# A change to a kernel

A Trainium2 kernel in raw Bass. Each change is traced through the code before it is run; then its result is given, and at the end why.

## The inputs

From the reference program:

~~~python
D_MODEL = 1024
BATCH = 1
SEQ = 1024
DEPTH = 2
DEC_BATCH = 8
DEC_SEQ = 8
PAST_LEN = 2048
PAGE_SIZE = 128
N_A_LAYERS = DEPTH // 2
N_B_LAYERS = DEPTH - N_A_LAYERS
A_HEADS = 8
A_DQK = D_MODEL // 16
A_DV = D_MODEL // A_HEADS
A_CHUNK = 64
A_F_BIAS_LO = 3.0
A_F_BIAS_HI = 6.0
B_HEADS = 8
B_D_NOPE = 128
B_D_ROPE = 64
B_D_V = 128
B_KV_RANK = D_MODEL // 4
B_Q_RANK = D_MODEL // 2
Q_BLOCK = 128
ROPE_THETA = 10000.0
ATTN_SCALE = (B_D_NOPE + B_D_ROPE) ** -0.5
N_EXPERTS = 16
N_GROUPS = 4
EXPERTS_PER_GROUP = N_EXPERTS // N_GROUPS
TOP_K = 2
D_EXPERT = D_MODEL // 2
MOE_BLOCK = 128
ALPHA = (2 * DEPTH) ** 0.25
BETA = (8 * DEPTH) ** -0.25
EPS = 1e-6
kernel_name = 'yoco_mlstm_mla_grouped_moe_decoder_step'
f32 = jnp.float32
~~~

The reference program's inputs, by name, type and shape:

~~~text
x_prompt: float32 [1, 1024, 1024]
x_sample: float32 [8, 8, 1024]
cache_latent: float32 [160, 128, 256]
cache_krope: float32 [160, 128, 64]
page_table: int32 [8, 16]
state_C: float32 [1, 8, 8, 64, 128]
state_n: float32 [1, 8, 8, 64]
state_m: float32 [1, 8, 8]
c_prompt: float32 [1, 1024]
c_sample: float32 [8, 1024]
ada_w: float32 [2, 1024, 6144]
ada_b: float32 [2, 6144]
ln_g: float32 [2, 2, 1024]
ln_b: float32 [2, 2, 1024]
a_w_in: float32 [1, 1024, 3088]
a_b_gates: float32 [1, 16]
a_norm_g: float32 [1, 1024]
a_w_out: float32 [1, 1024, 1024]
b_w_kv_a: float32 [1024, 320]
b_kv_norm_g: float32 [256]
b_w_uk: float32 [256, 8, 128]
b_w_uv: float32 [256, 8, 128]
b_w_dq: float32 [1, 1024, 512]
b_q_norm_g: float32 [1, 512]
b_w_uq: float32 [1, 512, 1536]
b_w_o: float32 [1, 1024, 1024]
router_w: float32 [1024, 16]
router_b: float32 [16]
e_w_gate: float32 [2, 16, 1024, 512]
e_w_up: float32 [2, 16, 1024, 512]
e_w_down: float32 [2, 16, 512, 1024]
~~~

## The kernel

This version passes the check below. Parts that the changes do not touch are left out, as marked.

~~~python
from contextlib import ExitStack
import math
import numpy as np
import concourse.bass as bass
from concourse import mybir
F32 = mybir.dt.float32
F32R = mybir.dt.float32r
I32 = mybir.dt.int32
ALU = mybir.AluOpType
ACT = mybir.ActivationFunctionType
AX = mybir.AxisListType.X
P = 128
D = 1024
KD = D // P
HALF = 512
SEQ = 1024
BATCHES, STEPS = 8, 8
NSAMP = BATCHES * STEPS
N = SEQ + NSAMP
PT = SEQ // P
TILES = PT + 1
# ... lines 22 to 27 left out
GATES = 2 * H
KVR, ROPE, QR = 256, 64, 512
# ... lines 30 to 34 left out
E, GROUPS, PER = 16, 4, 4
FE = 512
FT = FE // P
SLOTS = (2 * N + E * (P - 1)) // P
TABLE = SLOTS + 3
# ... lines 40 to 42 left out
NEG = -1.0e30
# ... lines 44 to 48 left out
def load_mods(eng, g, dst, layer, which, sample, sem):
    at = (layer * 6 + which) * D
    if not sample:
        eng.dma_start(dst[:, :], g.mods[0:1, at:at + D].broadcast_to([P, D])).then_inc(sem, 16)
    else:
        for b in range(BATCHES):
            src = g.mods[1 + b:2 + b, at:at + D].broadcast_to([STEPS, D])
            eng.dma_start(dst[b * STEPS:(b + 1) * STEPS, :], src).then_inc(sem, 16)
def stage_front(nc, g):
# ... lines 58 to 60 left out
    with nc.cleanup_on_exit(), ExitStack() as ctx:
        def sb(n, s, d=F32):
            return ctx.enter_context(nc.sbuf_tensor(f"in_{n}", s, d))
        def sem(n):
            return nc.alloc_semaphore(f"in_{n}")
# ... lines 66 to 83 left out
        cT, ex, sc = sb("c", [P, KD * 9]), sb("c_exp", [P, KD * 9]), sb("c_silu", [P, KD * 9])
        aout, ab = moved[:, 0:HALF], moved[:, HALF:D]
        psT = ctx.enter_context(nc.psum_tensor("in_psT", [P, KD, P], F32))
        ps = ctx.enter_context(nc.psum_tensor("in_ps", [P, 3, HALF], F32))
        psG = ctx.enter_context(nc.psum_tensor("in_psG", [P, 2, HALF], F32))
# ... lines 89 to 109 left out
        CS, NC = STEPS, PT + BATCHES
        at = [g.x_at + 6 * D * 4, mods_at]
        ends = (g.x_at + TILES * D * 4, mods_at + 4 * D * 4)
        def place(n, shape, where):
# ... lines 114 to 119 left out
        wide = place("gate_wide", [H, 4, P], 1)
# ... lines 121 to 152 left out
        def _(sp):
# ... lines 154 to 182 left out
            def spread(dst, src):
                sp.dma_start(dst[0:PT].rearrange("t h s -> h t s"), chunks(src)[0]).then_inc(s_gst, 16)
                sp.dma_start(dst[PT:TILES, :, 0:NSAMP].rearrange("t h s -> (t h) s"), src[:, SEQ:N]).then_inc(s_gst, 16)
# ... lines 186 to 239 left out
        def lower(v, c, i, par):
            v.wait_ge(s_hi, KD * c + i * 2 + par + 1)
            at = (slice(None), c % 2, bass.ds(i * 2 + par, 1), slice(None))
            nc.vector.tensor_tensor(wl[at].rearrange("p o n -> p (o n)"), raw[:, par, :],
                                    wh[at].rearrange("p o n -> p (o n)").bitcast(F32), ALU.subtract).then_inc(s_lo, 1)
        @block.vector
        def _(v):
# ... lines 247 to 257 left out
            nc.vector.tensor_tensor(sc[:], cT[:], ex[:], ALU.mult).then_inc(s_silu, 1)
            def modulate(t):
# ... lines 260 to 264 left out
                else:
                    x = whole_at(PT).rearrange("p k (b t) -> p k b t", b=BATCHES)
                    shape = [P, KD, BATCHES, STEPS]
# ... lines 268 to 272 left out
            def lower_h(t):
                v.wait_ge(s_hh, t + 1)
                nc.vector.tensor_tensor(lower_at(t), whole_at(t), upper_at(t).bitcast(F32), ALU.subtract).then_inc(s_hl, 1)
# ... lines 276 to 286 left out
            def lower_first(k):
                v.wait_ge(s_hi, k + 1)
                nc.vector.tensor_tensor(wl[:, 0, k, :], w0[:, k, :], wh[:, 0, k, :].bitcast(F32),
                                        ALU.subtract).then_inc(s_lo, 1)
# ... lines 291 to 325 left out
            def gate_parts():
# ... lines 327 to 338 left out
                V.tensor_tensor(gabs[:], mn[:], gabs[:], ALU.subtract).then_inc(s_gabs, 1)
# ... lines 340 to 342 left out
            def gate_logf():
                v.wait_ge(s_ln, 1)
                V.tensor_tensor(lf[:], mn[:], gabs[:], ALU.subtract).then_inc(s_lf, 1)
            def sums_out():
# ... lines 347 to 352 left out
                V.tensor_tensor(g.u[:], g.gates[:, :, 0:H], btok[:], ALU.subtract).then_inc(s_u, 1)
# ... lines 354 to 389 left out
            def before(part):
                lo, n = ((0, P), (PT, CS))[part]
# ... lines 392 to 483 left out
        def _(pe):
# ... lines 485 to 521 left out
            def product(dst, t, n, high, low, first=False):
                for k in range(KD):
# ... lines 524 to 527 left out
                    up, lw = hh[:, k, t * P:t * P + n], hl[:, k, t * P:t * P + n]
# ... lines 529 to 551 left out
            def gate_product(z):
                cols = slice(z * HALF, min((z + 1) * HALF, N))
                dst = psG[0:2 * GATES, z % 2, 0:cols.stop - cols.start]
                if z == 2:
                    pe.wait_ge(s_ge, 1)
                for k in range(KD):
                    up, lw = (hh[:, k, cols], hl[:, k, cols]) if z < 2 else (hS[:, k, 0:NSAMP], hS[:, k, NSAMP:])
# ... lines 559 to 584 left out
            def turn_back():
# ... lines 586 to 592 left out
                T.matmul(psG[:, 1, 0:H * NC], g.ones[0:H, :], decd[:], start=True, stop=True).then_inc(s_back, 1)
# ... lines 594 to 617 left out
        def _(act):
# ... lines 619 to 624 left out
            def constants():
                act.dma_start(g.tri[:], g.const["tri"]).then_inc(s_tri, 16)
# ... lines 627 to 630 left out
                act.dma_start(g.h2[N:N + 1, :], room[0:1, 0:D]).then_inc(s_const, 16)
# ... lines 632 to 715 left out
def stage_mlstm(nc, g):
    ORDER = (0, PT) + tuple(range(1, PT))
    LAST = len(ORDER) - 1
    S = ORDER.index(PT)
    with nc.cleanup_on_exit(), ExitStack() as ctx:
        def sb(n, s, d=F32):
            return ctx.enter_context(nc.sbuf_tensor(f"m_{n}", s, d))
        def sem(n):
            return nc.alloc_semaphore(f"m_{n}")
# ... lines 725 to 740 left out
        psY = ctx.enter_context(nc.psum_tensor("m_psY", [P, 4, P], F32))
# ... lines 742 to 776 left out
        def _(sp):
            def rows(i, dst, src, sems):
                t, s, sample = at(i)
                if not sample:
                    sp.dma_start(dst(slice(0, P)), src(slice(t * P, t * P + P))).then_inc(sems[s], 16)
# ... lines 782 to 947 left out
        def _(po):
# ... lines 949 to 952 left out
            def keys(i):
# ... lines 954 to 959 left out
                G.tensor_tensor(by_head(kw[:, s, :]), by_head(qk[:, s, HALF:D]),
                                kfac[:, t, :].unsqueeze(2).broadcast_to([P, H, DK]), ALU.mult).then_inc(s_kw, 1)
            def queries(i):
# ... lines 963 to 965 left out
                if sample:
                    po.wait_ge(s_qk[s], loads(i))
                    G.tensor_tensor(by_head(qsT[:, s, :, :].rearrange("p a t -> p (a t)")), by_head(qk[:, s, 0:HALF]),
                                    g.factors[:, 0, t, :].unsqueeze(2).broadcast_to([P, H, DK]), ALU.mult).then_inc(s_qs, 1)
# ... lines 970 to 1012 left out
            G.tensor_tensor(Mb[:, S % 2, :, 0:NSAMP], Mb[:, S % 2, :, 0:NSAMP],
                            g.lmask[:].unsqueeze(1).broadcast_to([P, H, NSAMP]), ALU.subtract).then_inc(s_smask, 1)
# ... lines 1015 to 1026 left out
        def _(act):
# ... lines 1028 to 1036 left out
            def exponentials(i):
# ... lines 1038 to 1043 left out
                for h in range(H):
                    dst = sixteen(ex[:, s, h, :]) if sample else ex[:, s, h, :]
# ... lines 1046 to 1070 left out
            def keep_y(i, a):
                t, s, sample = at(i)
                act.wait_ge(s_Y, 2 * i + a + 1)
                if sample:
                    A.copy(g.mixT[:, 4 * a:4 * a + 4, SEQ:N].rearrange("p k (a b) -> p k a b", b=16),
                           psY[:].rearrange("p k (a b) -> p k a b", b=32)[:, :, :, 0:16]).then_inc(s_Yc, 1)
                else:
                    A.copy(g.mixT[:, 4 * a:4 * a + 4, t * P:(t + 1) * P], psY[:]).then_inc(s_Yc, 1)
# ... lines 1079 to 1111 left out
        def _(v):
# ... lines 1113 to 1127 left out
            def weigh(i):
                s = i % 2
                v.wait_ge(s_sel, i + 1)
                v.wait_ge(s_S, i + 1)
                for b in range(2):
                    V.tensor_tensor(ex[:, s, b:H:2, :], ex[:, s, b:H:2, :],
                                    psT[:, b, :].rearrange("p (h s) -> p h s", h=4), ALU.mult)
                v.drain()
                v.sem_inc(s_P, 1)
# ... lines 1137 to 1200 left out
def stage_out_proj(nc, g, layer, weight, x_prompt, x_sample, norm=None):
    with nc.cleanup_on_exit(), ExitStack() as ctx:
        def sb(n, s, d=F32):
            return ctx.enter_context(nc.sbuf_tensor(f"o{layer}_{n}", s, d))
        def sem(n):
            return nc.alloc_semaphore(f"o{layer}_{n}")
# ... lines 1207 to 1221 left out
        ps = ctx.enter_context(nc.psum_tensor(f"o{layer}_ps", [P, 2, D], F32))
# ... lines 1223 to 1227 left out
        s_hi, s_lo, s_ld, s_gate, s_rw, s_ng, s_mh, s_ml, s_Y, s_read, s_var, s_sd, s_h2, s_T, s_hT, s_R, s_done = (
            sem(x) for x in ("w_upper", "w_lower", "side_loaded", "gate_loaded", "router_loaded", "norm_loaded", "mix_upper",
# ... lines 1230 to 1236 left out
        PARTS = ((0, 1), (1, 4), (4, PT))
        @block.sync
        def _(sp):
            def again(j):
                lo, hi = PARTS[j]
# ... lines 1242 to 1245 left out
            for k in range(KD):
                if k >= 6:
                    sp.wait_ge(s_lo, k - 5)
                sp.dma_start(land[k], weight[k * P:(k + 1) * P, :]).then_inc(s_w[k], 16)
            load_mods(sp, g, gate, layer, GATE1, False, s_gate)
            again(0)
            sp.dma_start(lg[:], g.ln_g[2 * layer:2 * layer + 1, :].broadcast_to([P, D])).then_inc(s_ld, 16)
            sp.dma_start(lb[:], g.ln_b[2 * layer:2 * layer + 1, :].broadcast_to([P, D])).then_inc(s_ld, 16)
# ... lines 1254 to 1256 left out
            sp.dma_start(rw[:, :, 0:E], g.router_w.rearrange("(k p) e -> p k e", p=P)).then_inc(s_rw, 16)
# ... lines 1258 to 1270 left out
        def _(pe):
            T = nc.tensor
            def project(t, ks):
# ... lines 1274 to 1278 left out
                for k in ks:
                    if t == 0:
                        pe.wait_ge(s_lo, k + 1)
                    up, lw = mh[:, par, k, 0:n], ml[:, par, k, 0:n]
                    for c in range(2):
                        dst, cols = ps[0:n, par, c * HALF:(c + 1) * HALF], slice(c * HALF, (c + 1) * HALF)
# ... lines 1285 to 1308 left out
            def fold_logits(t):
# ... lines 1310 to 1315 left out
                T.matmul(psL[0:n, 0:E], parts[:, 0:n], fold[:], start=True, stop=True).then_inc(s_L, 1)
# ... lines 1317 to 1331 left out
        def _(act):
# ... lines 1333 to 1348 left out
            def logits_out(t):
                n = rows_of(t)
                act.wait_ge(s_L, t + 1)
                S.copy(g.logits[0:n, t, :], psL[0:n, 0:E]).then_inc(s_done, 1)
# ... lines 1353 to 1383 left out
        def _(v):
# ... lines 1385 to 1389 left out
            V.tensor_tensor(fold[:], g.ident[:, 0:E], g.ident[:, 32:32 + E], ALU.add)
            for j in (2, 3):
                v.drain()
                V.tensor_tensor(fold[:], fold[:], g.ident[:, 32 * j:32 * j + E], ALU.add)
            v.drain()
            v.sem_inc(s_fold, 1)
            def lower(t):
                n, par = rows_of(t), t % 2
                v.wait_ge(s_mh, t + 1)
                V.tensor_tensor(ml[:, par, :, 0:n], g.mixT[:, :, t * P:t * P + n], mh[:, par, :, 0:n].bitcast(F32),
                                ALU.subtract).then_inc(s_ml, 1)
            def normalise(t):
# ... lines 1402 to 1421 left out
                V.tensor_scalar(z[0:n, :], z[0:n, :], mv[0:n, 0:1], sd[0:n, 0:1], ALU.subtract, ALU.mult)
# ... lines 1423 to 1438 left out
            for k in range(KD):
                v.wait_ge(s_hi, k + 1)
                if norm is not None:
                    V.scalar_tensor_tensor(out=wl[:, k, :], in0=land[k], scalar=ng[:, k:k + 1],
                                           in1=wh[:, k, :].bitcast(F32), op0=ALU.mult, op1=ALU.subtract).then_inc(s_lo, 1)
                else:
                    V.tensor_tensor(wl[:, k, :], land[k], wh[:, k, :].bitcast(F32), ALU.subtract).then_inc(s_lo, 1)
            lower(1)
            v.wait_ge(s_gate, 16)
            for t in range(PT):
                normalise(t)
                if t == 0:
                    v.wait_ge(s_ld, 64)
# ... lines 1452 to 1466 left out
def stage_experts(nc, g, layer):
    with nc.cleanup_on_exit(), ExitStack() as ctx:
        def sb(n, s, d=F32):
            return ctx.enter_context(nc.sbuf_tensor(f"e{layer}_{n}", s, d))
        def sem(n):
            return nc.alloc_semaphore(f"e{layer}_{n}")
# ... lines 1473 to 1479 left out
        tokens, tok = sb("tokens", [P, SLOTS], I32), sb("tok", [P, 1], I32)
# ... lines 1481 to 1486 left out
        psG = ctx.enter_context(nc.psum_tensor(f"e{layer}_psG", [P, 2, FE], F32))
        psH = ctx.enter_context(nc.psum_tensor(f"e{layer}_psH", [P, FT, P], F32))
        psY = ctx.enter_context(nc.psum_tensor(f"e{layer}_psY", [P, 2, HALF], F32))
        s_raw = [sem(f"weights_loaded{z}") for z in range(3)]
        s_hi = [sem(f"upper_parts{z}") for z in range(3)]
        s_lo = [sem(f"lower_parts{z}") for z in range(3)]
        s_used = [sem(f"weights_used{z}") for z in range(3)]
        s_tok, s_ask, s_x, s_xt, s_xh, s_xl, s_xu = (sem(n) for n in (
# ... lines 1495 to 1502 stand in the diff
        def scratch(n, shape, d=F32):
            t = nc.alloc_sbuf_tensor_at(f"e{layer}_{n}", shape, d, offset=at[0])
            at[0] += -(-math.prod(shape[1:]) * 4 // 32) * 32
            return t
# ... lines 1507 to 1520 stand in the diff
        full = scratch("full", [P, TABLE, E])
        slotf, fresh, taken = (scratch(n, [P, TABLE]) for n in ("slot_float", "fresh", "taken"))
        assert at[0] <= routing_at + 2 * UNIT * 4
# ... lines 1524 to 1529 stand in the diff
                with eng.If(used > b + 1):
                    body(b)
                with eng.Else():
                    eng.sem_inc(s_end, 1)
        @block.sync
        def _(sp):
# ... lines 1536 to 1539 left out
            def load(z, b):
                with sp.If(table(sp, g.slot_fresh, b) > 0):
                    e = table(sp, g.slot_expert, b) + layer * E
# ... lines 1543 to 1548 left out
            sp.dma_start(rb[:], g.router_b.broadcast_to([P, E])).then_inc(s_ld, 16)
            sp.dma_start(counts[:], g.const["counts"]).then_inc(s_ld, 16)
            for z in range(3):
                fetch(z, layer * E)
            sp.wait_ge(s_tab, 1)
# ... lines 1554 to 1561 left out
            if layer == 0:
                used = table(sp, g.slots_used, 0)
                with sp.Fori(0, SLOTS) as b:
                    with sp.If(used > b):
                        sp.sem_inc(s_fill, 16)
                    with sp.Else():
                        sp.dma_start(g.yrows[bass.ds(b * P, P), :], g.h2[0:P, :]).then_inc(s_fill, 16)
                    sp.drain()
                sp.wait_ge(s_fill, 16 * SLOTS)
        @block.gpsimd
        def _(po):
            def gather(rows):
                nc.gpsimd.indirect_dma_start(xg[:], None, g.h2, bass.IndirectOffsetOnAxis(rows, axis=0)
                                             ).then_inc(s_x, 16)
            po.wait_ge(s_tok, 1)
            gather(tokens[:, 0:1])
            po.wait_ge(s_tab, 1)
            def slot(b):
                po.wait_ge(s_x, 16 * b + 16)
                nc.gpsimd.tensor_copy(tok[:], tokens[:, bass.ds(b + 1, 1)])
                po.drain()
                po.wait_ge(s_xt, b + 1)
                po.sem_inc(s_ask, 1)
                gather(tok[:])
            slots(po, slot)
        @block.tensor
        def _(pe):
# ... lines 1589 to 1611 left out
            def up(b):
# ... lines 1613 to 1619 left out
            def turn_hidden(b):
                pe.wait_ge(s_hid, b + 2)
                for f in range(FT):
                    mm = T.transpose(psH[:, f, :], hid[:, f * P:(f + 1) * P], g.ident[:])
                mm.then_inc(s_ht, 1)
            def down(b):
                pe.wait_ge(s_hl, b + 1)
                pe.wait_ge(s_out, b + 1)
                for c in range(PIECES):
                    pe.wait_ge(s_lo[DOWN], b * PIECES + PIECES + c + 1)
                    for y2 in range(2):
                        mm = piece(psY[:, y2, :], hh, hl, DOWN, c, 1,
                                   lambda k: slice(k * D + y2 * HALF, k * D + (y2 + 1) * HALF))
                mm.then_inc(s_used[DOWN], 1)
            def slot(b):
                pe.wait_ge(s_xl, b * 2 + 2)
                turn_x(b + 1)
                up(b)
                pe.wait_ge(s_silu, b + 1)
                gate(b + 1, 0)
                turn_hidden(b)
                gate(b + 1, 1)
# ... lines 1642 to 1653 stand in the diff
            turn_x(0)
            gate(0, 0)
            gate(0, 1)
            pe.wait_ge(s_tab, 1)
            slots(pe, slot)
            last = table(pe, g.slots_used, 0) - 1
            up(last)
# ... lines 1661 to 1663 left out
        def _(act):
# ... lines 1665 to 1681 left out
            def copy_hidden(b):
                act.wait_ge(s_ht, b + 1)
                S.copy(hh[:], psH[:]).then_inc(s_hh, 1)
            def store(b):
                act.wait_ge(s_used[DOWN], b + 2)
                act.wait_ge(s_st, 16 * b + 32)
                for z in range(2):
                    S.copy(y[:, z * HALF:(z + 1) * HALF], psY[:, z, :])
# ... lines 1690 to 1692 left out
            def slot(b, first=False):
                now, soon = (table(act, g.slot_fresh, b + j) for j in range(2))
                renew(GATE, b + 1, soon, b + 1)
                if not first:
# ... lines 1697 to 1704 left out
                renew(UP, b + 1, soon, b + 1, range(1))
                copy_hidden(b)
                renew(UP, b + 1, soon, b + 1, range(1, 2))
                silu(b + 1)
                renew(UP, b + 1, soon, b + 1, range(2, PIECES))
            act.sem_inc(s_st, 32)
            act.sem_inc(s_out, 1)
# ... lines 1712 to 1717 stand in the diff
            copy_x(0)
            copy_x(1)
            silu(0)
            act.wait_ge(s_tab, 1)
            used = table(act, g.slots_used, 0)
            with act.If(used > 1):
# ... lines 1724 to 1726 left out
            with act.Fori(1, SLOTS - 1) as b:
# ... lines 1728 to 1732 left out
            with act.If(used > 1):
                store(act.value_load(g.slots_used[0:1, 0:1], min_val=2, max_val=SLOTS) - 2)
# ... lines 1735 to 1742 left out
        def _(v):
            V = nc.vector
            def lower(z, b, pieces=range(PIECES)):
                for c in pieces:
                    v.wait_ge(s_hi[z], b * PIECES + PIECES + c + 1)
                    at = slice(c * PC, (c + 1) * PC)
                    V.tensor_tensor(wl[:, z, at], raw[:, z, at], wh[:, z, at].bitcast(F32), ALU.subtract
# ... lines 1750 to 1757 left out
            def lower_x(b, half):
                v.wait_ge(s_xh, b * 2 + half + 1)
                at = (slice(None), slice(half * 4, half * 4 + 4), slice(None))
                V.tensor_tensor(xl[at], psX[at], xh[at].bitcast(F32), ALU.subtract).then_inc(s_xl, 1)
# ... lines 1762 to 1765 left out
            def lower_hidden(b):
                v.wait_ge(s_hh, b + 1)
                V.tensor_tensor(hl[:], psH[:], hh[:].bitcast(F32), ALU.subtract).then_inc(s_hl, 1)
# ... lines 1769 to 1779 left out
            def wide(a, n=E):
                return a.unsqueeze(2).broadcast_to([P, TILES, n])
            def first_largest(values, hot, n):
                down = g.count_down[:, E - n:E].unsqueeze(1).broadcast_to([P, TILES, n])
                V.tensor_reduce(mx[:], values, AX, ALU.max)
                v.drain()
                V.tensor_tensor(hot, values, wide(mx[:], n), ALU.is_equal)
                v.drain()
                V.tensor_tensor(hot, hot, down, ALU.mult)
                v.drain()
                V.tensor_reduce(mx[:], hot, AX, ALU.max)
# ... lines 1791 to 1796 stand in the diff
                v.drain()
                V.reciprocal(sc[:], sc[:])
                v.drain()
                v.wait_ge(s_ld, 32)
# ... lines 1801 to 1817 stand in the diff
                w4 = work[:].rearrange("p t (g x) -> p t g x", g=GROUPS)
                V.tensor_tensor(w4, s4, gi[:].unsqueeze(3).broadcast_to([P, TILES, GROUPS, PER]), ALU.mult)
# ... lines 1820 to 1839 stand in the diff
                v.drain()
                V.reciprocal(ws[:], ws[:])
                v.drain()
                for k in range(2):
# ... lines 1844 to 1882 stand in the diff
                v.drain()
                places = desti[:].rearrange("p k t -> p (k t)")
                V.tensor_scalar(parti[:, 0, :], places, 7, None, ALU.arith_shift_right)
                V.tensor_scalar(parti[:, 1, :], places, P - 1, None, ALU.bitwise_and)
# ... lines 1887 to 1909 stand in the diff
                V.tensor_tensor(fresh[:, 1:], slotf[:, 1:], slotf[:, 0:TABLE - 1], ALU.is_gt)
                v.drain()
                V.tensor_tensor(fresh[:], fresh[:], taken[:], ALU.mult)
                v.drain()
                V.tensor_copy(g.slot_fresh[:], fresh[:])
                v.drain()
                v.sem_inc(s_tab, 1)
# ... lines 1917 to 1938 stand in the diff
            renew(DOWN, last, table(v, g.slot_fresh, last))
            multiply(last)
            lower_hidden(last)
def stage_combine(nc, g, layer, last):
    with nc.cleanup_on_exit(), ExitStack() as ctx:
        def sb(n, s, d=F32):
            return ctx.enter_context(nc.sbuf_tensor(f"c{layer}_{n}", s, d))
        def sem(n):
            return nc.alloc_semaphore(f"c{layer}_{n}")
        RING = 4
        zr, junk = sb("z", [P, RING, D]), sb("squares", [P, D])
        total, nmean, ssq, sd = (sb(n, [P, 2]) for n in ("total", "minus_mean", "sum_squares", "sd"))
        eps, diag = sb("eps", [P, 1]), sb("diagonal", [P, 2, P])
        lg, lbS, gate = sb("lg", [P, D]), sb("lb_sample", [NSAMP, D]), sb("gate", [P, 2, D])
        lb33, both_rows, ones = sb("lb33", [33, D]), sb("lb_rows", [33, D], F32R), sb("ones33", [33, P], F32R)
        ya, yb = sb("ya", [P, RING, D]), sb("yb", [P, RING, D])
        psN = ctx.enter_context(nc.psum_tensor(f"c{layer}_psN", [P, 2, D], F32))
        s_zero, s_lb, s_lg, s_lbS, s_gate, s_gateS, s_row, s_low = (sem(x) for x in (
# ... lines 1957 to 1983 left out
        def _(po):
            def gather(t):
                n, r = rows_of(t), t % RING
                for k, y in enumerate((ya, yb)):
# ... lines 1988 to 1996 left out
        def _(pe):
            T = nc.tensor
            pe.wait_ge(s_low, 1)
            for t in range(PT):
# ... lines 2001 to 2005 left out
                for a in range(2):
                    cols = slice(a * HALF, (a + 1) * HALF)
                    T.matmul(psN[:, par, cols], ones[:], both_rows[:, cols], start=True, stop=False)
                    T.matmul(psN[:, par, cols], diag[:, par, :], g.x[:, t, cols], start=False, stop=True).then_inc(s_mm, 1)
        @block.scalar
        def _(act):
            S = nc.scalar
            def first(t):
# ... lines 2014 to 2017 left out
                S.activation(zr[0:n, r, :], ya[0:n, r, :], ACT.Copy, scale=g.weight[0:n, 0, t:t + 1]).then_inc(s_first, 1)
# ... lines 2019 to 2025 left out
            S.activation(junk[:, 0:1], g.ones[:, 0:1], ACT.Sqrt)
            S.copy(ones[:], g.ones[0:33, :])
            act.wait_ge(s_lb, 32)
            S.copy(both_rows[:], lb33[:]).then_inc(s_row, 1)
            for t in range(3):
                first(t)
            for t in range(TILES):
# ... lines 2033 to 2041 left out
                if t + 3 < TILES:
                    first(t + 3)
# ... lines 2044 to 2049 left out
        def _(v):
# ... lines 2051 to 2055 left out
            def both(t):
# ... lines 2057 to 2059 left out
                V.scalar_tensor_tensor(out=z, in0=yb[0:n, r, :], scalar=g.weight[0:n, 1, t:t + 1], in1=z,
# ... lines 2061 to 2069 left out
            def residual(t):
                n, par, z = rows_of(t), t % 2, zr[0:rows_of(t), t % RING, :]
                v.drain()
                V.scalar_tensor_tensor(out=z, in0=g.x[0:n, t, :], scalar=ALPHA, in1=z, op0=ALU.mult, op1=ALU.add,
                                       accum_out=total[0:n, par:par + 1])
# ... lines 2075 to 2087 left out
            v.wait_ge(s_row, 1)
# ... lines 2089 to 2111 left out
def stage_combine_latents(nc, g):
    KVA = KVR + ROPE
    half = ROPE // 2
    LAST = TILES - 1
    with nc.cleanup_on_exit(), ExitStack() as ctx:
        def sb(n, s, d=F32):
            return ctx.enter_context(nc.sbuf_tensor(f"l_{n}", s, d))
        def sem(n):
            return nc.alloc_semaphore(f"l_{n}")
# ... lines 2121 to 2142 left out
        both_rows, ones = sb("bias_rows", [33, KVA + QR], F32R), sb("ones33", [33, P], F32R)
# ... lines 2144 to 2305 left out
        def _(act):
# ... lines 2307 to 2318 left out
            def first(i):
                t, n = i, rows_of(i)
                act.wait_ge(s_g[i % 2], 32 * (i // 2) + 32)
                S.activation(y[0:n, i % 2, 0, :], y[0:n, i % 2, 0, :], ACT.Copy,
                             scale=g.weight[0:n, 0, t:t + 1]).then_inc(s_first, 1)
# ... lines 2324 to 2402 left out
        def _(v):
# ... lines 2404 to 2459 left out
            def lower_x(i, z):
                n = rows_of(i)
                v.wait_ge(s_xh, 2 * i + z + 1)
                V.tensor_tensor(xl[:, 4 * z:4 * z + 4, 0:n], psT[:, 4 * z:4 * z + 4, 0:n],
                                xh[:, 4 * z:4 * z + 4, 0:n].bitcast(F32), ALU.subtract).then_inc(s_xl, 1)
# ... lines 2465 to 2505 left out
            def lower_cq(i):
                t, n = i, rows_of(i)
                v.wait_ge(s_out, i + 1)
                V.tensor_tensor(g.cql[:, :, t * P:t * P + n], psC[:, :, 0:n],
                                g.cqh[:, :, t * P:t * P + n].bitcast(F32), ALU.subtract).then_inc(s_cql, 1)
# ... lines 2511 to 2551 left out
def stage_attend(nc, g):
# ... lines 2553 to 2556 left out
    with nc.cleanup_on_exit(), ExitStack() as ctx:
        def sb(n, s, d=F32):
            return ctx.enter_context(nc.sbuf_tensor(f"a_{n}", s, d))
        def sem(n):
            return nc.alloc_semaphore(f"a_{n}")
# ... lines 2562 to 2580 left out
        total, rs8, inv = sb("total", [P, 1]), sb("rsum_new", [P, 1]), sb("total_inverse", [P, 1])
# ... lines 2582 to 2636 left out
        def _(sp):
# ... lines 2638 to 2640 left out
            def weights(h):
                for dst, src in ((wn[:].rearrange("p k n -> p (k n)"), g.w_nope), (wk[:].rearrange("p k n -> p (k n)"), g.w_uk),
                                 (wv[:].rearrange("p k n -> p (k n)"), g.w_uv)):
                    sp.dma_start(dst, src[bass.ds(h, 1)].rearrange("o p n -> (o p) n")).then_inc(s_w, 16)
# ... lines 2645 to 2676 left out
        def _(po):
# ... lines 2678 to 2690 left out
            def load_norm(z):
                for dst, src in ((lgh, g.ln_g), (lbh, g.ln_b)):
                    po.dma_start(dst, src[1:2, z * HALF:(z + 1) * HALF].broadcast_to([P, HALF])).then_inc(s_ln, 16)
# ... lines 2694 to 2728 left out
        def _(pe):
# ... lines 2730 to 2789 left out
            def values(h, par2, c):
# ... lines 2791 to 2913 left out
        def _(act):
# ... lines 2915 to 2951 left out
            def head(pair, par2, more=True):
# ... lines 2953 to 2972 left out
                def copy_turned(t, i, c):
                    par, n = t % 2, 4 if i is None else i + 1
                    act.wait_ge(s_T, h * TILE_COUNT + t + 1)
                    for lo in range(0, n, 4):
                        hi = min(n, lo + 4)
# ... lines 2978 to 3049 left out
        def _(v):
            V = nc.vector
            def lower(pair, par2):
                v.wait_ge(s_wh, pair * 2 + par2 + 1)
                V.tensor_tensor(wnl[:], wn[:], wnh[:].bitcast(F32), ALU.subtract).then_inc(s_wl, 1)
                if not par2:
                    v.wait_ge(s_wrh, pair + 1)
                    V.tensor_tensor(wrl[:], wr[:], wrh[:].bitcast(F32), ALU.subtract).then_inc(s_wrl, 1)
# ... lines 3058 to 3260 left out
CONST_SHAPES = {k: (v.shape, v.dtype) for k, v in constants().items()}
RESIDENT = ("ident", "tri", "lmask", "qmask", "smask", "zmask", "count_down", "count_up", "steps")
def build(nc, ins, const, outs, stages=99):
# ... lines 3264 to 3304 left out
    with ctx:
        def dram(n, s, d=F32):
            return nc.dram_tensor(n, s, d, kind="Internal").ap()
        def sb(n, s, d=F32):
            return ctx.enter_context(nc.sbuf_tensor(n, s, d))
# ... lines 3310 to 3319 left out
        g.ones = sb("ones", [P, P])
        g.resident = {}
        for k in RESIDENT:
            shape, _ = CONST_SHAPES[k]
            g.resident[k] = sb(f"c_{k}", list(shape))
        g.ident = g.resident["ident"]
        g.tri = g.resident["tri"]
# ... lines 3327 to 3331 left out
        g.count_up = g.resident["count_up"]
        g.steps = g.resident["steps"]
        g.logits = sb("logits", [P, TILES, E])
        g.weight = sb("weight", [P, 2, TILES])
# ... lines 3336 to 3338 left out
        g.slots_used = sb("slots_used", [P, 1], I32)
        with ExitStack() as gated:
            def gsb(n, s):
                return gated.enter_context(nc.sbuf_tensor(n, s, F32))
# ... lines 3343 to 3359 left out
        with nc.sbuf_tensor("mixT1", [P, KD, N], F32) as g.mixT:
            with ExitStack() as attending:
                def asb(n, s):
                    return attending.enter_context(nc.sbuf_tensor(n, s, F32))
# ... lines 3364 to 3407 left out
~~~

## The check

Each version is built for the chip and then run in the instruction-level simulator with its race detector on. The run must end, and the outputs must be finite and agree with the reference within bounds. A version can fail by a data race, a semaphore race, a deadlock, NaN or inf, wrong values, a read of memory that it has not written, or a refusal by the build. The simulator fills memory that was never written with NaN and refuses most reads of bytes that still belong to an earlier tile. The race detector takes semaphore waits and drains, with what follows from them, as order. Queue order serves between TensorE's matmuls and transposes, except in the row-tile case below; on another engine it does not order a compute instruction's write after an earlier compute instruction's read, whatever the distance. It also counts as data races, when nothing orders them, two engines on one PSUM bank and 32-partition quadrant, reads included; two matmuls from different row tiles of one tiling mode into one bank and quadrant; and two Pool instructions in which different Q7 cores both read or both write the same 16 partitions, the cores being counted from each operand's start partition. A wait on an engine's compute instruction covers its earlier compute instructions. Most reads of SBUF or PSUM bytes last written under another tensor's name are refused, padding included.

## Change 1, to the kernel above

~~~diff
--- before.py
+++ after.py
@@ -1495,8 +1495,9 @@
             "tokens_ready", "rows_asked", "rows_gathered", "rows_turned", "xT_upper", "xT_lower", "xT_half_used"))
         s_silu, s_hid, s_ht, s_hh, s_hl, s_out, s_st, s_fill, s_end = (sem(n) for n in (
             "silu_ready", "hidden_ready", "hidden_turned", "hT_upper", "hT_lower", "y_out", "y_stored", "unused_filled", "passed"))
-        s_ld, s_e, s_oh, s_cnt, s_hot, s_num, s_tab = (sem(x) for x in (
-            "side_loaded", "exp_ready", "choices", "counted", "places_ready", "tokens_summed", "tables_ready"))
+        s_ld, s_e, s_oh, s_cnt, s_num, s_tab = (sem(x) for x in (
+            "side_loaded", "exp_ready", "choices", "counted", "tokens_summed", "tables_ready"))
+        s_low_tri, s_slot, s_row = (sem(x) for x in ("triangle_ready", "slots_ready", "rows_ready"))
         block = ctx.enter_context(nc.Block())
         GATE, UP, DOWN = range(3)
         at = [routing_at]
@@ -1507,14 +1508,16 @@
         sh3 = [P, TILES, E]
         rb, counts = scratch("bias", [P, E]), scratch("counts", [P, P + TILES])
         sc, sel, work = scratch("scores", sh3), scratch("sel", sh3), scratch("work", sh3)
-        oh = [scratch("first", sh3), scratch("second", sh3)]
+        chosen, marked = scratch("chosen", [P, 2, TILES, E]), scratch("marked", [P, 2, TILES, E])
+        oh = [chosen[:, k, :, :] for k in range(2)]
         gs, gm, gi = (scratch(n, [P, TILES, GROUPS]) for n in ("gs", "gm", "gi"))
-        pr = scratch("pairs", [P, TILES, GROUPS, 3])
+        pr = scratch("pairs", [P, TILES, GROUPS, 6])
         mx, ws = scratch("mx", [P, TILES]), scratch("ws", [P, TILES])
-        both, tot, place = scratch("both", sh3), scratch("tot", sh3), scratch("place", sh3)
-        carry = scratch("carry", [P, TILES + 1, E])
-        more = scratch("more", [P, E, TILES])
-        blocks, ends, tmp = scratch("blocks", [P, E]), scratch("ends", [P, 2, E]), scratch("start", [P, E])
+        both, place = scratch("both", [P, TILES + 1, E], F32R), scratch("place", sh3)
+        before, every = scratch("before", [P, P], F32R), scratch("every", [P, P], F32R)
+        more, least = scratch("more", [P, E, TILES]), scratch("least", [P, E, TILES])
+        upto, summed = scratch("upto", [P, E, E]), scratch("summed", [P, E, E])
+        blocks, ends, tmp = scratch("blocks", [P, E]), scratch("ends", [P, E]), scratch("start", [P, E])
         destf, desti = scratch("dest_float", [P, 2, TILES]), scratch("dest_whole", [P, 2, TILES], I32)
         parti, partf = scratch("part_whole", [P, 2, 2 * TILES], I32), scratch("part_float", [P, 2, 2 * TILES])
         hot_slot, hot_row = scratch("hot_slot", [P, 2, TILES, SLOTS], F32R), scratch("hot_row", [P, 2, TILES, P], F32R)
@@ -1524,6 +1527,11 @@
         def table(eng, t, at):
             most = E - 1 if t is g.slot_expert else SLOTS
             return eng.value_load(t[0:1, bass.ds(at, 1)], min_val=1 if t is g.slots_used else 0, max_val=most)
+        def hot_rows(v, k, lo, hi):
+            shape = [P, hi - lo, P]
+            return v.tensor_tensor(hot_row[:, k, lo:hi, :], counts[:, 0:P].unsqueeze(1).broadcast_to(shape),
+                                     partf[:, 1, k * TILES + lo:k * TILES + hi].unsqueeze(2).broadcast_to(shape),
+                                     ALU.is_equal)
         def slots(eng, body):
             used = table(eng, g.slots_used, 0)
             with eng.Fori(0, SLOTS - 1) as b:
@@ -1642,12 +1650,17 @@
                 down(b)
             pe.sem_inc(s_used[DOWN], 1)
             pe.wait_ge(s_oh, 1)
+            pe.wait_ge(s_low_tri, 1)
             b2 = both[:].rearrange("p t e -> p (t e)")
-            T.matmul(psY[:, 0, 0:TILES * E], g.tri[:, 2, :], b2, start=True, stop=True)
-            T.matmul(psY[:, 1, 0:TILES * E], g.ones[:], b2, start=True, stop=True).then_inc(s_cnt, 1)
-            for k in range(2):
-                pe.wait_ge(s_hot, k + 1)
-                for t in range(TILES):
+            T.matmul(psY[:, 0, 0:(TILES + 1) * E], before[:], b2, start=True, stop=False)
+            for s in range(1, TILES + 1):
+                mm = T.matmul(psY[:, 0, s * E:(TILES + 1) * E], every[:], b2[:, 0:(TILES + 1 - s) * E],
+                              start=False, stop=(s == TILES))
+            mm.then_inc(s_cnt, 1)
+            pe.wait_ge(s_slot, 1)
+            for j, (k, lo, hi) in enumerate(((0, 0, TILES), (1, 0, 5), (1, 5, TILES))):
+                pe.wait_ge(s_row, j + 1)
+                for t in range(lo, hi):
                     mm = T.matmul(psH[:, 0, 0:SLOTS], hot_row[:, k, t, :], hot_slot[:, k, t, :],
                                   start=(k == 0 and t == 0), stop=(k == 1 and t == TILES - 1))
             mm.then_inc(s_num, 1)
@@ -1712,6 +1725,10 @@
             for z in range(3):
                 act.sem_inc(s_hi[z], PIECES)
             S.activation(sc[:], g.logits[:], ACT.Exp, scale=-1.0).then_inc(s_e, 1)
+            S.copy(before[:], g.tri[:, 2, :])
+            S.copy(every[:], g.ones[:])
+            act.drain()
+            act.sem_inc(s_low_tri, 1)
             upper(GATE, 0)
             upper(UP, 0)
             act.wait_ge(s_xt, 1)
@@ -1791,6 +1808,14 @@
                 v.drain()
                 V.tensor_tensor(hot, down, wide(mx[:], n), ALU.is_equal)
                 v.drain()
+            def tables_of_counts():
+                up = g.count_up[:, 0:E]
+                V.memset(both[:, TILES - 1:TILES + 1, :].bitcast(F32), 0.0)
+                V.tensor_copy(least[:], g.steps[:].unsqueeze(1).broadcast_to([P, E, TILES]))
+                V.tensor_tensor(upto[:], up.unsqueeze(2).broadcast_to([P, E, E]), up.unsqueeze(1).broadcast_to([P, E, E]),
+                                ALU.is_ge)
+                v.drain()
+                V.memset(least[:, 0, 0:1], -1.0)
             def choose():
                 v.wait_ge(s_e, 1)
                 V.tensor_scalar(sc[:], sc[:], 1.0, None, ALU.add)
@@ -1801,17 +1826,11 @@
                 V.tensor_tensor(sel[:], sc[:], rb[:].unsqueeze(1).broadcast_to(sh3), ALU.add)
                 v.drain()
                 s4 = sel[:].rearrange("p t (g x) -> p t g x", g=GROUPS)
-                V.tensor_tensor(pr[:], s4[:, :, :, 0:3], s4[:, :, :, 1:4], ALU.add)
-                V.tensor_tensor(gs[:], s4[:, :, :, 0], s4[:, :, :, 3], ALU.add)
-                v.drain()
-                V.tensor_reduce(gm[:], pr[:], AX, ALU.max)
-                v.drain()
-                V.tensor_tensor(pr[:, :, :, 0:2], s4[:, :, :, 0:2], s4[:, :, :, 2:4], ALU.add)
-                V.tensor_tensor(gs[:], gs[:], gm[:], ALU.max)
-                v.drain()
-                V.tensor_tensor(gs[:], gs[:], pr[:, :, :, 0], ALU.max)
-                v.drain()
-                V.tensor_tensor(gs[:], gs[:], pr[:, :, :, 1], ALU.max)
+                V.tensor_tensor(pr[:, :, :, 0:3], s4[:, :, :, 0:3], s4[:, :, :, 1:4], ALU.add)
+                V.tensor_tensor(pr[:, :, :, 3:5], s4[:, :, :, 0:2], s4[:, :, :, 2:4], ALU.add)
+                V.tensor_tensor(pr[:, :, :, 5], s4[:, :, :, 0], s4[:, :, :, 3], ALU.add)
+                v.drain()
+                V.tensor_reduce(gs[:], pr[:], AX, ALU.max)
                 v.drain()
                 first_largest(gs[:], gi[:], GROUPS)
                 V.tensor_scalar(gm[:], gi[:], -1.0, -NEG, ALU.add, ALU.mult)
@@ -1820,20 +1839,21 @@
                 v.drain()
                 V.tensor_tensor(w4, w4, gm[:].unsqueeze(3).broadcast_to([P, TILES, GROUPS, PER]), ALU.add)
                 v.drain()
-                first_largest(work[:], oh[0][:], E)
-                V.scalar_tensor_tensor(out=work[:], in0=oh[0][:], scalar=4 * NEG, in1=work[:], op0=ALU.mult, op1=ALU.add)
-                v.drain()
-                first_largest(work[:], oh[1][:], E)
-                V.tensor_tensor(both[:], oh[0][:], oh[1][:], ALU.add)
-                v.drain()
-                V.memset(both[NSAMP:P, TILES - 1, :], 0.0)
-                V.memset(carry[:, 0, :], 0.0)
+                first_largest(work[:], oh[0], E)
+                V.scalar_tensor_tensor(out=work[:], in0=oh[0], scalar=4 * NEG, in1=work[:], op0=ALU.mult, op1=ALU.add)
+                v.drain()
+                first_largest(work[:], oh[1], E)
+                V.tensor_tensor(both[:, 0:PT, :], oh[0][:, 0:PT, :], oh[1][:, 0:PT, :], ALU.add)
+                V.tensor_tensor(both[0:NSAMP, PT, :], oh[0][0:NSAMP, PT, :], oh[1][0:NSAMP, PT, :], ALU.add)
                 v.drain()
                 v.sem_inc(s_oh, 1)
-            def score(k):
-                V.tensor_tensor(work[:], sc[:], oh[k][:], ALU.mult)
-                v.drain()
-                V.tensor_reduce(g.weight[:, k, :], work[:], AX, ALU.add)
+            by_choice = [P, 2, TILES * E]
+            def marked_sums(values, dst):
+                V.tensor_tensor(marked[:].rearrange("p k t e -> p k (t e)"),
+                                values[:].rearrange("p t e -> p (t e)").unsqueeze(1).broadcast_to(by_choice),
+                                chosen[:].rearrange("p k t e -> p k (t e)"), ALU.mult)
+                v.drain()
+                V.tensor_reduce(dst.rearrange("p k t -> p (k t)"), marked[:].rearrange("p k t e -> p (k t) e"), AX, ALU.add)
                 v.drain()
             def weigh():
                 V.tensor_tensor(ws[:], g.weight[:, 0, :], g.weight[:, 1, :], ALU.add)
@@ -1844,39 +1864,22 @@
                     V.tensor_tensor(g.weight[:, k, :], g.weight[:, k, :], ws[:], ALU.mult)
             def count():
                 v.wait_ge(s_cnt, 1)
-                V.tensor_copy(tot[:].rearrange("p t e -> p (t e)"), psY[:, 1, 0:TILES * E])
-                v.drain()
-                for t in range(TILES):
-                    V.tensor_tensor(carry[:, t + 1, :], carry[:, t, :], tot[:, t, :], ALU.add)
-                    v.drain()
-                V.tensor_tensor(more[:], carry[:, TILES, :].unsqueeze(2).broadcast_to([P, E, TILES]),
-                                g.steps[:].unsqueeze(1).broadcast_to([P, E, TILES]), ALU.is_gt)
-                V.tensor_tensor(place[:], carry[:, 0:TILES, :],
-                                psY[:, 0, 0:TILES * E].rearrange("p (t e) -> p t e", e=E), ALU.add)
+                counted = psY[:, 0, 0:TILES * E].rearrange("p (t e) -> p t e", e=E)
+                total = psY[:, 0, TILES * E:(TILES + 1) * E]
+                V.tensor_tensor(more[:], total.unsqueeze(2).broadcast_to([P, E, TILES]), least[:], ALU.is_gt)
                 v.drain()
                 V.tensor_reduce(blocks[:], more[:], AX, ALU.add)
                 v.drain()
-                V.tensor_scalar(blocks[:, 0:1], blocks[:, 0:1], 1.0, None, ALU.max)
-                v.drain()
-                V.tensor_copy(ends[:, 0, :], blocks[:])
-                v.drain()
-                a, k = 0, 1
-                while k < E:
-                    V.tensor_tensor(ends[:, 1 - a, k:E], ends[:, a, k:E], ends[:, a, 0:E - k], ALU.add)
-                    V.tensor_copy(ends[:, 1 - a, 0:k], ends[:, a, 0:k])
-                    v.drain()
-                    a, k = 1 - a, 2 * k
-                V.tensor_tensor(tmp[:], ends[:, a, :], blocks[:], ALU.subtract)
-                v.drain()
-                V.tensor_scalar(tmp[:], tmp[:], float(P), None, ALU.mult)
-                v.drain()
-                V.tensor_tensor(place[:], place[:], tmp[:].unsqueeze(1).broadcast_to(sh3), ALU.add)
-                v.drain()
-                for k in range(2):
-                    V.tensor_tensor(work[:], place[:], oh[k][:], ALU.mult)
-                    v.drain()
-                    V.tensor_reduce(destf[:, k, :], work[:], AX, ALU.add)
-                    v.drain()
+                V.tensor_tensor(summed[:], upto[:], blocks[:].unsqueeze(1).broadcast_to([P, E, E]), ALU.mult)
+                v.drain()
+                V.tensor_reduce(ends[:], summed[:], AX, ALU.add)
+                v.drain()
+                V.tensor_tensor(tmp[:], ends[:], blocks[:], ALU.subtract)
+                v.drain()
+                V.scalar_tensor_tensor(out=place[:], in0=tmp[:].unsqueeze(1).broadcast_to(sh3), scalar=float(P),
+                                       in1=counted, op0=ALU.mult, op1=ALU.add)
+                v.drain()
+                marked_sums(place, destf[:])
                 V.memset(destf[NSAMP:P, :, TILES - 1:TILES], float(2 * SLOTS * P))
                 v.drain()
                 V.tensor_copy(desti[:], destf[:])
@@ -1887,23 +1890,24 @@
                 v.drain()
                 V.tensor_copy(partf[:], parti[:])
                 v.drain()
+                by_slot = [P, 2 * TILES, SLOTS]
                 ids = counts[:, P:P + TILES].unsqueeze(2).broadcast_to([P, TILES, SLOTS])
+                V.tensor_tensor(hot_slot[:].rearrange("p k t s -> p (k t) s"),
+                                counts[:, 0:SLOTS].unsqueeze(1).broadcast_to(by_slot),
+                                partf[:, 0, :].unsqueeze(2).broadcast_to(by_slot), ALU.is_equal)
+                v.drain()
                 for k in range(2):
-                    slot_of, row_of = (partf[:, j, k * TILES:(k + 1) * TILES] for j in range(2))
-                    V.tensor_tensor(hot_slot[:, k, :, :], counts[:, 0:SLOTS].unsqueeze(1).broadcast_to([P, TILES, SLOTS]),
-                                    wide(slot_of, SLOTS), ALU.is_equal)
-                    V.tensor_tensor(hot_row[:, k, :, :], counts[:, 0:P].unsqueeze(1).broadcast_to([P, TILES, P]),
-                                    wide(row_of, P), ALU.is_equal)
-                    v.drain()
                     V.tensor_tensor(hot_slot[:, k, :, :], hot_slot[:, k, :, :].bitcast(F32), ids, ALU.mult)
-                    v.drain()
-                    v.sem_inc(s_hot, 1)
-                return a
-            def tables(a):
+                v.drain()
+                v.sem_inc(s_slot, 1)
+                hot_rows(V, 0, 0, TILES).then_inc(s_row, 1)
+                hot_rows(V, 1, 0, 5).then_inc(s_row, 1)
+                hot_rows(V, 1, 5, TILES).then_inc(s_row, 1)
+            def tables():
                 V.tensor_scalar(slotf[:], slotf[:], float(E - 1), None, ALU.min)
                 V.memset(fresh[:, 0:1], 1.0)
-                V.tensor_tensor(taken[:], ends[:, a, E - 1:E].broadcast_to([P, TABLE]), g.count_up[:], ALU.is_gt)
-                V.tensor_copy(g.slots_used[:], ends[:, a, E - 1:E])
+                V.tensor_tensor(taken[:], ends[:, E - 1:E].broadcast_to([P, TABLE]), g.count_up[:], ALU.is_gt)
+                V.tensor_copy(g.slots_used[:], ends[:, E - 1:E])
                 V.tensor_copy(g.dest[:], destf[:])
                 v.drain()
                 V.tensor_copy(g.slot_expert[:], slotf[:])
@@ -1917,22 +1921,23 @@
             v.sem_inc(s_hid, 1)
             for z in range(3):
                 v.sem_inc(s_lo[z], PIECES)
+            tables_of_counts()
             choose()
-            score(0)
-            a = count()
-            score(1)
-            weigh()
-            V.tensor_tensor(full[:], ends[:, a, :].unsqueeze(1).broadcast_to([P, TABLE, E]),
+            marked_sums(sc, g.weight[:])
+            count()
+            v.wait_ge(s_num, 1)
+            V.tensor_scalar(tokens[:], psH[:, 0, 0:SLOTS], float(N), None, ALU.add).then_inc(s_tok, 1)
+            V.tensor_tensor(full[:], ends[:].unsqueeze(1).broadcast_to([P, TABLE, E]),
                             g.count_up[:].unsqueeze(2).broadcast_to([P, TABLE, E]), ALU.is_le)
             v.drain()
-            v.wait_ge(s_num, 1)
-            V.tensor_scalar(tokens[:], psH[:, 0, 0:SLOTS], float(N), None, ALU.add).then_inc(s_tok, 1)
             V.tensor_reduce(slotf[:], full[:], AX, ALU.add)
             v.drain()
-            tables(a)
+            tables()
             lower(GATE, 0)
             lower_x(0, 0)
             lower_x(0, 1)
+            weigh()
+            v.drain()
             lower(UP, 0)
             slots(v, slot)
             last = table(v, g.slots_used, 0) - 1
~~~

### Trace

1. Hunks in order.
   - Semaphores: `s_hot` goes; `s_low_tri`, `s_slot`, `s_row` come.
   - Scratch: `chosen`, `marked`, `least`, `upto`, `summed`, `before`, `every` are new; `both` becomes [P, 10, 16] F32R; `pr` gets 6 columns; `tot` and `carry` go; `ends` loses a dimension.
   - `hot_rows` helper.
   - TensorE: counting becomes ten matmuls into `psY[:, 0]`; token sums wait on `s_slot` and `s_row`.
   - ScalarE: copies into `before` and `every`.
   - VectorE: `tables_of_counts`, pair sums, `both`, `marked_sums`, `count`, `tables`, and the order of the calls.

2. Does the scratch still fit? TILES = 9, E = 16, SLOTS = 4208 // 128 = 32, TABLE = 35. Bytes: rb and counts 640; sc, sel, work 1728; chosen and marked 2304; gs, gm, gi 480; pr 864; mx, ws 128; both 640; place 576; before, every 1024; more, least 1152; upto, summed 2048; blocks, ends, tmp 192; destf, desti 192; parti, partf 320; hot_slot 2304; hot_row 9216; full 2240; three tables 480. The total is 26528. `UNIT` is not printed; one expert matrix is 1024 * 512 / 128 = 4096 floats per partition, so two would be 32768 bytes. Fits with about 6 KiB over on that reading.

3. Is every byte of `both` written before TensorE reads it? `V.memset(both[:, TILES-1:TILES+1, :].bitcast(F32), 0.0)` zeroes rows 8 and 9. A drain inside `tables_of_counts` follows. `choose` then writes rows 0..7 on all partitions and row 8 on partitions 0..63. Partitions 64..127 of row 8 keep zero, as the removed memset gave. A drain precedes `v.sem_inc(s_oh, 1)`, so the writes have landed.

4. ScalarE's operands: `S.copy(before[:], g.tri[:, 2, :])` and `S.copy(every[:], g.ones[:])` read the two residents that TensorE read in the old matmuls. `act.drain()` stands before `act.sem_inc(s_low_tri, 1)`, and TensorE has `pe.wait_ge(s_low_tri, 1)`. That orders them. Nothing ScalarE waits on here depends on TensorE's count, so no cycle arises.

5. Is the counting arithmetic right? The first matmul covers columns 0:160, start=True. For s = 1 it adds `every` times rows 0..8 to columns 16:160; for s = 5, rows 0..4 to 80:160; for s = 9, row 0 to 144:160. Column block t receives the triangle part of row t plus the totals of rows 0..t-1, the old `carry[t]` plus place. Block 9 receives zero plus all nine totals. Shapes match: (10-s)*16 on both sides. All values are 0, 1 or 2 against 0 or 1, exact in F32R.

6. Does accumulating over subranges work? 160 fp32 is 640 bytes, in one bank. The Trainium skill's PSUM page says the first flagged matmul clears the bank's bits and sets those it writes; later unflagged ones add where set. All 160 are set by the first. The stop flag falls only on columns 144:160, and the skill says that flag has no observable effect on hardware. The same-engine order of TensorE serves, and `mm.then_inc(s_cnt, 1)` is on the last.

7. VectorE count. `more` reads one PSUM input, `total`, and SBUF `least`; `place` has `tmp` in SBUF and `counted` in PSUM. One PSUM tensor each is legal. `least[:, 0, 0:1]` is set to -1 after a drain, so expert 0 counts at least one block even with total 0, replacing the max with 1. Experts above 0 use `steps` unchanged. Later drains in `choose` complete that memset.

8. `upto[i, j] = up[i] >= up[j]`; the reduction gives ends[i] = sum of blocks[0..i], the inclusive scan, given that `count_up` ascends as its use as slot index requires. `tmp = ends - blocks` is the start, times 128 plus counted. Each step has a drain.

9. `pr`: columns 0:3 are pairs 01, 12, 23; 3:5 are 02, 13; 5 is 03. All six are written, drained, and reduced by max to `gs`. Same maximum as before.

10. `marked_sums`: operands [P, 2, 144]; the reduction takes [P, 18, 16] to 18 values in (k t) order, matching `g.weight` and `destf`. For `sc` it follows drains in `choose`. In `count` the drain after the reduce precedes the `destf` memset at partition 64. `marked` is reused only after a drain.

11. Tokens. `hot_slot` is written for both k, drained, multiplied in place for k = 0 and 1 on disjoint halves, drained, then `s_slot` is raised. `hot_rows` covers tiles (0, 0..8), (1, 0..4), (1, 5..8); partf columns 0..8, 9..13, 14..17. Each raises `s_row` on completion, and TensorE waits for 1, 2, 3 in that order. Flags: start at (0,0), stop at (1,8). VectorE raises all three before its wait on `s_num`, so no cycle.

12. Bank conflicts? `psH[:, 0, 0:32]` fills while VectorE is no longer reading PSUM for `psY`: the `place` read precedes drains before `s_slot`. `tokens` reads `psH` after `s_num`. The next `psY` and `psH` writes lie behind `pe.wait_ge(s_tab, 1)`, which VectorE raises after both reads.

13. Moved `weigh`: could `lower(UP, 0)` overwrite `ws`, or could `weigh` write over `wl` GATE? `v.drain()` separates it from `lower(UP, 0)`. `routing_at` is left out; no printed line puts the scratch over what `lower(GATE, 0)` or `lower_x` wrote, and `tables` still drains before `lower(GATE, 0)`. `g.weight` is next read in the combine stage. TensorE's reads of `hot_row`, `before` and `every` end before `s_num`, hence before any later overwrite by VectorE.

14. Remaining reads: `full`, `taken`, `slots_used` use `ends` in its new two-dimensional form, and no old index `a` remains. `tokens` raises `s_tok` on the writing instruction. Names: no printed line of this stage rebinds `before`, `least` or `s_row`.

15. Legality of F32R: both operands of the count matmuls are F32R. The memset through `bitcast(F32)` writes zeros, unaffected by rounding; whether the builder objects to such a producer the Trainium skill does not say.

16. Weighing: no fault was met. The riskiest new access is TensorE's read of `both`, `before` and `every`; `pe.wait_ge(s_oh, 1)` with `pe.wait_ge(s_low_tri, 1)` closes it. The residual doubts are the unseen `routing_at` and the builder's view of the F32R memset. The forecast is that the version passes.

Verdict before the run: it passes the check (chance of passing: 85 in 100).

### Result

The version passed the check.

## Why change 1 passed

A near version was refused by the build:

~~~text
AssertionError: tensor_tensor on nc.gpsimd: is_equal with in0 dt.float32, in1 dt.float32 and out dt.float32r has no Pool-engine datapath: with a floating-point out the Pool engine runs only pow, or add, subtract and mult on floating-point inputs (neuron-cc: NCC_IBIR766 "the Pool engine only supports pow/add/subtract/mult for float TensorTensor", or NCC_IXCG966 / NCC_IXCG083 when in0 is a 32- or 64-bit integer); use nc.vector.tensor_tensor
  line 3366, in build: stage_experts(nc, g, 0)
  line 1580, in stage_experts: @block.gpsimd
  line 1587, in _: hot_rows(nc.gpsimd, 1, 0, 5).then_inc(s_row1, 1)
[cut]
~~~

From that version to this one (the hunks that bear on the fault; 2 others are left out):

~~~diff
--- before.py
+++ after.py
@@ -1529,7 +1528,7 @@
             most = E - 1 if t is g.slot_expert else SLOTS
             return eng.value_load(t[0:1, bass.ds(at, 1)], min_val=1 if t is g.slots_used else 0, max_val=most)
-        def hot_rows(eng, k, lo, hi):
+        def hot_rows(v, k, lo, hi):
             shape = [P, hi - lo, P]
-            return eng.tensor_tensor(hot_row[:, k, lo:hi, :], counts[:, 0:P].unsqueeze(1).broadcast_to(shape),
+            return v.tensor_tensor(hot_row[:, k, lo:hi, :], counts[:, 0:P].unsqueeze(1).broadcast_to(shape),
                                      partf[:, 1, k * TILES + lo:k * TILES + hi].unsqueeze(2).broadcast_to(shape),
                                      ALU.is_equal)
@@ -1583,8 +1582,4 @@
                 nc.gpsimd.indirect_dma_start(xg[:], None, g.h2, bass.IndirectOffsetOnAxis(rows, axis=0)
                                              ).then_inc(s_x, 16)
-            po.wait_ge(s_ld, 32)
-            po.wait_ge(s_part, 1)
-            hot_rows(nc.gpsimd, 1, 0, 5).then_inc(s_row1, 1)
-            hot_rows(nc.gpsimd, 1, 5, TILES).then_inc(s_row1, 1)
             po.wait_ge(s_tok, 1)
             gather(tokens[:, 0:1])
@@ -1664,6 +1659,6 @@
             mm.then_inc(s_cnt, 1)
             pe.wait_ge(s_slot, 1)
-            for k, lo, hi in ((0, 0, 5), (0, 5, TILES), (1, 0, 5), (1, 5, TILES)):
-                pe.wait_ge(s_row1 if k else s_row0, 2 if lo else 1)
+            for j, (k, lo, hi) in enumerate(((0, 0, TILES), (1, 0, 5), (1, 5, TILES))):
+                pe.wait_ge(s_row, j + 1)
                 for t in range(lo, hi):
                     mm = T.matmul(psH[:, 0, 0:SLOTS], hot_row[:, k, t, :], hot_slot[:, k, t, :],
@@ -1907,6 +1901,7 @@
                 v.drain()
                 v.sem_inc(s_slot, 1)
-                hot_rows(V, 0, 0, 5).then_inc(s_row0, 1)
-                hot_rows(V, 0, 5, TILES).then_inc(s_row0, 1)
+                hot_rows(V, 0, 0, TILES).then_inc(s_row, 1)
+                hot_rows(V, 1, 0, 5).then_inc(s_row, 1)
+                hot_rows(V, 1, 5, TILES).then_inc(s_row, 1)
             def tables():
                 V.tensor_scalar(slotf[:], slotf[:], float(E - 1), None, ALU.min)
~~~

The place most easily broken is the producer of `hot_row`: which engine may run an `is_equal` whose output is F32R. Here all three calls, such as `hot_rows(V, 1, 0, 5).then_inc(s_row, 1)`, run on VectorE.

The near version issued the two halves for k = 1 as `hot_rows(nc.gpsimd, 1, 0, 5)` and `hot_rows(nc.gpsimd, 1, 5, TILES)`. The build stopped at the first. Its message gives the deciding rule: with a floating-point output, Pool `tensor_tensor` runs only pow, or add, subtract and mult on floating-point inputs. The rule comes from the message. Only the engine differs for that call; operands and dtypes are the same.

The order also holds. One engine now raises `s_row` three times, and `pe.wait_ge(s_row, j + 1)` takes the pieces in the order VectorE issues them. `hot_slot` is drained before `v.sem_inc(s_slot, 1)`.

The counting sum holds because its first matmul opens all 160 columns of one bank with `start=True`, and the nine shifted matmuls only add. `s_oh` and `s_low_tri` cover their operands. Whether the refused Pool instruction would misbehave on a chip: not run.

The trace in hindsight. Step 11 decided it: three VectorE pieces, three increments, three waits in the same order. It did not ask whether `is_equal` into F32R is legal on the issuing engine, which is where the near version fell.

Step 5 is looser than the code in "All values are 0, 1 or 2": `scalar=4 * NEG` pushes the first choice below every other, so the two choices differ and `both` holds only 0 or 1. Exactness stands. The byte total recounts to 26528.

Step 2 guessed `UNIT`, and step 13 rested on the left-out `routing_at`; the result settles that the scratch fits and that its placement does no harm in this build and simulator run, though not the value of `UNIT`. It also settles step 15: the builder took the F32R `both` zeroed through `bitcast(F32)`.

To carry over. When comparison masks with an F32R output are placed on or moved between engines, check that the issuing engine accepts that operation and output dtype, then that each TensorE wait matches the order of its producer's increments.
